# A change to a kernel

A Trainium2 kernel in raw Bass. Each change is traced through the code before it is run; then its result is given, and at the end why.

## The inputs

From the reference program:

~~~python
D_MODEL = 1024
BATCH = 1
SEQ = 256
DEPTH = 2
N_EVEN = (DEPTH + 1) // 2
N_ODD = DEPTH // 2
EPS = 1e-6
GDN_HEADS = D_MODEL // 256
GDN_DK = 128
GDN_DV = 128
GDN_CONV = 4
GDN_CHUNK = 64
SB_HEADS = D_MODEL // 128
SB_DH = 64
SB_BLOCK = 128
RET_HEADS = D_MODEL // 256
RET_DK = 256
RET_DV = 512
RET_CHUNK = 128
ROPE_BASE = 10000.0
FFN_HIDDEN = ((8 * D_MODEL // 3 + 255) // 256) * 256
GDN_QK = GDN_HEADS * GDN_DK
GDN_VW = GDN_HEADS * GDN_DV
SB_W = SB_HEADS * SB_DH
HYB_SPLITS = (GDN_QK, GDN_QK, GDN_VW, GDN_VW, GDN_HEADS, GDN_HEADS, SB_W, SB_W, SB_W)
HYB_IN = sum(HYB_SPLITS)
CONV_CH = 2 * GDN_QK + GDN_VW
MIX_W = GDN_VW + SB_W
RET_QK = RET_HEADS * RET_DK
RET_VW = RET_HEADS * RET_DV
RET_SPLITS = (RET_QK, RET_QK, RET_VW, RET_VW)
RET_IN = sum(RET_SPLITS)
MIX_WIDTH = D_MODEL
LRU_WIDTH = MIX_WIDTH // 2
LRU_BLOCKS = 8
LRU_BLOCK_DIM = LRU_WIDTH // LRU_BLOCKS
CONV_WIDTH = 4
LRU_C = 8.0
N_HEADS = 8
HEAD_DIM = (MIX_WIDTH - LRU_WIDTH) // N_HEADS
def setup_inputs(seed=0):
    out = dict(first_inputs(seed))
    for name, value in second_inputs(seed + 1).items():
        if name != "x":
            out[name + "_2"] = value
    return out
def setup_inputs(seed=0):
    import zlib
    import numpy as np
    out = dict(_drawn_inputs(seed))
    spreads = {}
    factors = {'sb_q_norm': 4.908,
     'sb_k_norm': 5.047,
     'lru_ba_2': 24.877,
     'lru_bx_2': 8.0,
     'cmp_pos_k_2': 33.556,
     'cmpk_b1_2': 50.342,
     'cmpk_b2_2': 64.0,
     'cmp_pos_v_2': 4.536,
     'cmpv_b1_2': 6.725,
     'cmpv_b2_2': 4.46,
     'gn_lru_g_2': 5.456,
     'gn_nsa_g_2': 5.116}
    for name, (base, spread) in spreads.items():
        noise = np.random.default_rng([zlib.crc32(name.encode()), seed]).standard_normal(out[name].shape)
        drawn = base * np.exp(spread * noise) if base else spread * noise
        out[name] = __import__('jax').numpy.asarray(drawn.astype(out[name].dtype))
    for name, factor in factors.items():
        out[name] = (out[name] * factor).astype(out[name].dtype)
    return out
~~~

## The kernel

This version passes the check below. Parts that the changes do not touch are left out, as marked.

~~~python
from contextlib import ExitStack
import numpy as np
import concourse.bass as bass
from concourse import mybir
F32 = mybir.dt.float32
F32R = mybir.dt.float32r
U32 = mybir.dt.uint32
ALU = mybir.AluOpType
AF = mybir.ActivationFunctionType
AX = mybir.AxisListType
P = 128
T = 256
# ... lines 13 to 23 left out
NEXP = 128
MIX_COLS = (12, 15, 0, 1, 2, 3, 13, 14, 8, 9, 10, 11, 4, 5, 6, 7)
UNIT = 1024
# ... lines 27 to 29 left out
def _place(table, items):
    at = 0
    for name, n in items:
        table[name] = (at, n)
        at += n
    return at
N_CST = _place(CST, [
# ... lines 37 to 43 stand in the diff
    [("bin", 16), ("conv", 16), ("convb", 4), ("ba", 4), ("bx", 4), ("lam", 4), ("gnl", 4), ("gnn", 4),
     ("posk", 32), ("posv", 32), ("b1k", 1), ("b2k", 1), ("b1v", 1)]])
# ... lines 46 to 50 left out
class Signal:
    def __init__(self, handle):
        self.handle, self.value, self.at, self.known = handle, 0, {}, False
    def up(self, name=None):
        self.value += 1
        if name is not None:
            self.mark(name)
        return self.handle, 1
# ... lines 59 to 61 left out
        self.at[name] = self.value
# ... lines 63 to 65 left out
    def now(self):
        assert self.value > 0
        return self.handle, self.value
class Trio:
    def __init__(self, name, make):
        self.pe, self.act, self.dve = (Signal(make(f"{name}_{e}")) for e in ("pe", "act", "dve"))
class Quiet:
    def then_inc(self, *a):
        return self
    def call(self, *a, **k):
# ... lines 76 to 82 stand in the diff
    def add(self, strand):
        self.live.append(strand)
    def run(self, steps):
        for _ in range(steps):
            if not self.live:
                return
            g = self.live.pop(0)
# ... lines 90 to 96 left out
        for _ in strand:
# ... lines 98 to 101 left out
def in_turn(*strands):
    strands = list(strands)
    while strands:
        for g in list(strands):
            try:
                next(g)
            except StopIteration:
                strands.remove(g)
                continue
            yield
# ... lines 112 to 117 left out
    def get(self, n, shape=None):
        for s in self.spans:
            if s[1] - s[0] >= n:
                v = self.buf[:, s[0]:s[0] + n]
                s[0] += n
                if shape:
                    names = "abcd"[:len(shape)]
                    v = v.rearrange(f"p ({' '.join(names)}) -> p {' '.join(names)}", **dict(zip(names, shape)))
                return v
        raise MemoryError(f"{n} words: {self.spans}")
# ... lines 128 to 132 left out
def bc(v, shape):
    return v.to_broadcast(list(shape))
def quarter(i):
    return slice(i * 128, (i + 1) * 128)
def heads4(v):
    return v.rearrange("p (h t) -> p h t", h=4)
def program(nc, dr, out):
    ctx = ExitStack()
    def sem(name):
        return ctx.enter_context(nc.semaphore(name))
    at = [nc.sbuf_base + (-nc.sbuf_base) % 32]
    def place(name, words, dt=F32, offset=None):
        if offset is None:
            offset = at[0]
            at[0] += 4 * words + (-4 * words) % 32
        return nc.alloc_sbuf_tensor_at(name, [P, words], dt, offset=offset)[:, :]
    o_g = at[0]
    gmem = place("gmem", 32768)
    hid = place("hid_r", 2 * FM * 256, F32R, o_g).rearrange("p (s k t) -> p s k t", s=2, k=FM)
    oT = place("ot_r", 2 * 16 * 256, F32R, o_g).rearrange("p (s k t) -> p s k t", s=2, k=16)
    alr = place("al_r", 3200, F32R, o_g)
    o_cr = at[0]
    cr = place("cr", 1024, F32R)
    crf = place("crf", 1024, F32, o_cr)
    o_xr = at[0]
# ... lines 158 to 181 stand in the diff
        return gmem[:, 32768 - 1024 * (i + 1):32768 - 1024 * i]
    def col(name, i=0, n=1):
        a = COL[name][0] + i
        return cols[:, a:a + n]
    def row(name, a=0, n=None):
        o, k = ROW[name]
        n = k if n is None else n
        return dr["rows"][o + a:o + a + n].partition_broadcast(P)
    def const(name, n=None):
# ... lines 191 to 197 stand in the diff
    ADDED = (7, 9)
    added = set()
    def add_plain(blocks):
        for m, q in blocks:
            (added if m in ADDED else plain).add(len(units))
            units.append((dr["ada_w"][0, m, q], UNIT))
    add_plain(FIRST)
    units += [(dr["hyb_qkv"][i], UNIT) for i in range(12)]
# ... lines 206 to 218 left out
    for l in range(2):
# ... lines 220 to 223 left out
        w_out2 = dr["w_out2"][l].rearrange("(k p) n -> k p n", p=P)
        for n in range(2):
            for i in range(2):
                scaled[len(units)] = [(512 * k, 512 * k + 512, col(f"gnl{l}", 2 * i + k)) for k in range(2)]
                units.append((dr["w_out2a"][l, n, i], UNIT))
        for k in range(4, 8):
            scaled[len(units)] = [(0, UNIT, col(f"gnn{l}", k - 4))]
# ... lines 231 to 237 stand in the diff
        return scaled.get(j, [(0, units[j][1], None)])
    halved = [j for j in range(NU) if j not in plain | added]
    place_of = {j: k for k, j in enumerate(halved)}
    def halves_of(j):
        n, k = units[j][1], place_of[j] % NSPLIT
# ... lines 243 to 254 left out
    W = Trio("unit", sem)
    X = Trio("main", sem)
    N = Trio("norm", sem)
    C = Trio("conv", sem)
    G = Trio("gdn", sem)
    K = Trio("stick", sem)
    A = Trio("ada", sem)
    R = Trio("ret", sem)
# ... lines 263 to 270 stand in the diff
    start_in, hyb_in, sh_in, rows_in = sem("start_in"), sem("hyb_in"), sem("sh_in"), sem("rows_in")
    col_in, x_in = sem("col_in"), sem("x_in")
    mod_in, nm1_in, ret_in = sem("mod_in"), sem("nm1_in"), sem("ret_in")
# ... lines 274 to 281 stand in the diff
    maskneg, sbmask, negtri, negones = (con[:, i, :] for i in range(4))
    alog, dtb, gdnn, sbq, sbk = M.get(4), M.get(4), M.get(128), M.get(64), M.get(64)
# ... lines 284 to 286 left out
    qkv = [M.get(1024, (4, 256)) for _ in range(3)]
# ... lines 288 to 308 left out
    g_, beta, gcs, gtot, eg, ekd, be = (gb[:, 8 * i:8 * i + 8] for i in range(7))
# ... lines 310 to 312 left out
    M = Room(gmem, [(2 * FM * 256, 32768 - 10240)])
# ... lines 314 to 317 left out
    M = Room(gmem, [(0, 32768 - 10240)])
# ... lines 319 to 329 left out
    rest = M.get(2048)
# ... lines 331 to 337 left out
    M = Room(gmem, [(0, 32768)])
# ... lines 339 to 343 left out
    cmpb = ccon[:, 0:240].rearrange("p (a h c) -> p a h c", a=2, h=8)
    cmpv, rmask = ccon[:, 240:242], ccon[:, 242:246]
# ... lines 346 to 364 left out
    nmx, smx, ivx = M.get(32, (2, 2, 8)), M.get(32, (2, 2, 8)), M.get(32, (2, 2, 8))
    gates = M.get(48, (2, 24))
# ... lines 367 to 381 stand in the diff
    slot = M.get(384, (3, 128))
    big = M.get(2048, (128, 16))
# ... lines 384 to 398 stand in the diff
    gabs = cr[:, 0:128].rearrange("p (s k n) -> p s k n", s=2, k=KD)
    def head(hh):
        return slice(64 * (hh // 4), 64 * (hh // 4) + 64), hh % 4
    lam8, lamt, qb8 = small_v[:, 76:84], small_v[:, 84:116], small_v[:, 116:124]
    rn, rt = small_v[:, 124:128], small_v[:, 128:132]
    BANKS = [(br, a, h0, 4 - 2 * a) for br, a in ((0, 1), (1, 1), (0, 0), (1, 0)) for h0 in range(0, 8, 4 - 2 * a)]
    def bank_of(st):
# ... lines 406 to 418 stand in the diff
    def order(s):
        bg = Weave()
        s["prologue"]()
        s["first_sums"]()
        for i, (m, q) in enumerate(FIRST):
# ... lines 424 to 590 left out
                s["ret_turn"](6 + k)
        bg.finish()
# ... lines 593 to 600 stand in the diff
    def mod_dst(m):
        return mod_rows[m // 2][0][:, 512 * (m % 2):512 * (m % 2) + 512]
# ... lines 603 to 610 left out
    def tensor_program(pe):
        n_unit = [0]
        drained = {}
        def claim(*banks):
            for b in banks:
                if b in drained:
                    pe.wait_ge(*drained.pop(b))
        def mm(o, pairs, first=True, final=True, skip=False):
            for i, (a, b) in enumerate(pairs):
                ins = pe.matmul(o, a, b, start=first and i == 0, stop=final and i == len(pairs) - 1,
                                skip_group_check=skip)
            return ins
# ... lines 623 to 631 left out
        def next_unit():
            j = n_unit[0]
            n_unit[0] += 1
            pe.wait_ge(*W.dve[j])
            return (j, *halves_of(j))
        def col_unit(o, src):
            j, hi, lo = next_unit()
            hi, lo = (v.rearrange("p (k n) -> p k n", k=KD) for v in (hi, lo))
            mm3(o, [(hi[:, k, :], lo[:, k, :], src[:, 0, k, :], src[:, 1, k, :])
                    for k in range(KD)]).then_inc(*W.pe.up(j))
        def wide_unit(b, src):
# ... lines 643 to 648 left out
            ins.then_inc(*W.pe.up(j))
# ... lines 650 to 1139 left out
        def att_scores(l, st):
            br, a, h0, nh, w_, _ = bank_of(st)
# ... lines 1142 to 1161 left out
        def att_values(l, st):
            br, a, h0, nh, _, last = bank_of(st)
# ... lines 1164 to 1196 left out
        def first_half(l, a, units_):
            for k, j, hi, lo in units_:
# ... lines 1199 to 1202 left out
                if a == 0:
                    ins.then_inc(*W.pe.up(j))
# ... lines 1205 to 1238 left out
        def scan(l):
            pe.wait_ge(sub_in[l], 32)
            for p in range(8):
# ... lines 1242 to 1244 left out
                for a in range(2):
                    for c in range(2):
                        ins = mm(bank(b)[:, quarter(2 * a + c)], [(pqT[:, 2 * p + c, quarter(a)], skT[:, c, :])])
                ins.then_inc(*X.pe.up(("ps", l, p)))
                drained[b] = X.act["ps", l, p]
                yield
# ... lines 1251 to 1279 stand in the diff
            col_unit(bank(e % 3)[:, 0:256], xr)
            drained[e % 3] = X.act["gelu", l, e]
        def peer_turn(l):
            claim(0, 1, 2, 3)
        def peer_v(l, e):
            c = e % 2
            if e == NEXP - 2:
                pe.wait_ge(*X.dve["c", l, NEXP - 1])
# ... lines 1288 to 1297 left out
            ins.then_inc(*W.pe.up(j))
# ... lines 1299 to 1301 left out
        order({"prologue": prologue, "first_sums": first_sums, "first_norm": first_norm, "modulate": modulate, "ada_norm": ada_norm, "qkv": qkv_, "conv": conv,
# ... lines 1303 to 1308 left out
               "cmp_values": cmp_values, "lru_gates": lru_gates, "lru_decay": lru_step, "lru_powers": lru_step,
               "lru_input": lru_step, "lru_scan": lru_step, "lru_y": lru_step, "lru_norm": lru_norm,
# ... lines 1311 to 1317 stand in the diff
        def f(o, a, func, **k):
            return act.activation(o, a, func, **k)
        def split(step=1):
            for j in ahead.to_split(step):
# ... lines 1322 to 1325 left out
                if k >= NSPLIT:
                    act.wait_ge(*W.pe[halved[k - NSPLIT]])
# ... lines 1328 to 1331 left out
                if c is None:
                    f(hi[:, a:b], raws[j % NRAW][:, a:b], AF.Copy).then_inc(*W.act.up(j))
                else:
                    f(hi[:, a:b], raws[j % NRAW][:, a:b], AF.Identity, scale=c).then_inc(*W.act.up(j))
# ... lines 1336 to 1340 left out
        def inverse_root(T_, name, v):
            act.wait_ge(*T_.dve[name, "var"])
            f(v, v, AF.Ln).then_inc(*T_.act.up())
            act.wait_ge(*T_.act.now)
            f(v, v, AF.Exp, scale=-0.5).then_inc(*T_.act.up((name, "root")))
        def softplus(T_, name, v, tmp):
# ... lines 1347 to 1349 left out
            f(a, a, AF.Exp, scale=-1.0).then_inc(*T_.act.up((name, "exp")))
            act.wait_ge(*T_.dve[name, "w"])
            f(q, w, AF.Ln).then_inc(*T_.act.up((name, "ln")))
        def hi_of(tag, dst, a, g, b):
            act.wait_ge(*N.pe[tag, "t", a, g])
            f(dst[:, 0, 4 * g:4 * g + 4, quarter(a)], bank(b).rearrange("p (k t) -> p k t", k=4),
              AF.Copy).then_inc(*N.act.up((tag, "hi", a, g)))
# ... lines 1357 to 1491 left out
        def stick():
            sq, sk, _ = sqkv
# ... lines 1494 to 1554 left out
        def ffn_gate(l, m):
            s_ = sg[:, m % 2, 0, :]
# ... lines 1557 to 1613 left out
        def mix_col(l, i):
# ... lines 1615 to 1620 left out
            for j in range(i - 3 if i == 15 else i - 1, i + 1):
                c = MIX_COLS[j]
                src = bank(j // 2 % 2)[:, 256 * (j % 2):256 * (j % 2) + 256]
                bias = col(f"bin{l}", c)
# ... lines 1625 to 1628 left out
                elif c < 12:
                    f(nqT[:, c - 8, :], src, AF.Identity, bias=qb8[:, 4 * l + c - 8:4 * l + c - 7],
                      scale=0.125).then_inc(*X.act.up(("col", l, j)))
# ... lines 1632 to 1637 left out
        def cmp_hidden(l):
            act.wait_ge(*S.pe["h", l])
            for i in range(2):
# ... lines 1641 to 1644 left out
                else:
                    act.wait_ge(*zeroed[l, "hv"])
                    f(hv4[:, :, :, 0:15], bc(h.unsqueeze(2), [64, 2, 4, 15]), AF.Gelu_apprx_tanh,
                      bias=col(f"b1v{l}")[r]).then_inc(*S.act.up(("h", l, 1)))
# ... lines 1649 to 1656 left out
        def lru_decay(l):
            for j, (dst, bias) in enumerate(((ra, "ba"), (ri, "bx"))):
                act.wait_ge(*L.pe["r", l, j])
                for m in range(4):
                    f(dst[:, m, :], PS[:, 4 + 2 * j + m // 2, 256 * (m % 2):256 * (m % 2) + 256], AF.Sigmoid,
                      bias=col(f"{bias}{l}", m)).then_inc(*L.act.up(("r", l, j) if m == 3 else None))
# ... lines 1663 to 1692 left out
        def att_exp(l, st):
            br, a, h0, nh, w_, _ = bank_of(st)
# ... lines 1695 to 1715 left out
        def nsa_turn(l, a):
            act.wait_ge(*S.dve["sum", l, a])
            if a == 0:
                act.wait_ge(*S.act["ss", l, 1])
            f(nscr, onsa[:, a, :], AF.Square, accum_out=rn[:, 2 + a:3 + a]).then_inc(*S.act.up(("ss", l, a)))
# ... lines 1721 to 1739 left out
        def peer_q(l, p, i):
            split()
            if i:
                act.wait_ge(*done())
                f(pqT[:, 2 * p:2 * p + 2, :], bank(p % 4).rearrange("p (m t) -> p m t", m=2),
                  AF.Copy).then_inc(*X.act.up(("pq", l, p)))
        def scan(l):
            for p in range(8):
                act.wait_ge(*X.pe["ps", l, p])
                for a in range(2):
                    f(sc2[a][:, 2 * p:2 * p + 2, :], bank(4 + p % 4)[:, 256 * a:256 * a + 256].rearrange(
                        "p (i k) -> p i k", i=2), AF.Copy).then_inc(*X.act.up(("ps", l, p) if a else None))
# ... lines 1752 to 1754 left out
        def router(l, a):
            for _ in range(16 * a + 2 + 8 + 12):
                yield
            act.wait_ge(*Q.dve["cv", l, a])
            gt = slot[:, 2, :].rearrange("p (h k) -> p h k", h=8)
            f(gt, gt, AF.Exp).then_inc(*Q.act.up(("gate", l, a)))
            yield
# ... lines 1762 to 1815 stand in the diff
            split()
            if e == NEXP - 8:
# ... lines 1818 to 1820 left out
        order({"prologue": prologue, "first_sums": first_sums, "first_norm": first_norm, "modulate": modulate, "ada_norm": ada_norm, "qkv": qkv_, "conv": conv,
# ... lines 1822 to 1828 left out
               "lru_input": lru_input, "lru_scan": lru_scan, "lru_y": lru_y, "lru_norm": lru_norm,
# ... lines 1830 to 1836 stand in the diff
        def ts(o, a, s1, s2, op0, op1=None):
            if op1 is None:
                return dve.tensor_scalar(o, a, s1, None, op0)
            return dve.tensor_scalar(o, a, s1, s2, op0, op1)
        def tt(o, a, b, op):
            return dve.tensor_tensor(o, a, b, op)
        def stt(o, a, s, b, op0, op1):
            return dve.scalar_tensor_tensor(out=o, in0=a, scalar=s, in1=b, op0=op0, op1=op1)
        def own(T_):
            dve.wait_ge(*T_.dve.now)
        def split(step=1):
            for j in ahead.to_split(step):
                hi, lo = halves_of(j)
                if j in whole:
                    dve.wait_ge(raw_in[j % NRAW], 16 * (j // NRAW + 1))
                    dve.wait_ge(*W.pe[halved[place_of[j] - NSPLIT]])
                    dve.tensor_copy(hi, raws[j % NRAW][:, 0:units[j][1]]).then_inc(*W.dve.up())
                    own(W)
                else:
                    dve.wait_ge(*W.act[j])
# ... lines 1857 to 1859 left out
                if c is None:
                    tt(lo[:, a:b], raws[j % NRAW][:, a:b], hi[:, a:b].bitcast(F32), ALU.subtract).then_inc(*W.dve.up(j))
                else:
                    stt(lo[:, a:b], raws[j % NRAW][:, a:b], c, hi[:, a:b].bitcast(F32), ALU.mult,
                        ALU.subtract).then_inc(*W.dve.up(j))
# ... lines 1865 to 1871 left out
        def root(T_, name, v, scale, eps):
            own(T_)
            ts(v, v, scale, eps, ALU.mult, ALU.add).then_inc(*T_.dve.up((name, "var")))
            dve.wait_ge(*T_.act[name, "root"])
            dve.reciprocal(v, v).then_inc(*T_.dve.up((name, "rstd")))
        def inverse_root(T_, name, v, scale, eps):
            own(T_)
            ts(v, v, scale, eps, ALU.mult, ALU.add).then_inc(*T_.dve.up((name, "var")))
            dve.wait_ge(*T_.act[name, "root"])
        def newton(T_, name, y, v, t):
            own(T_)
            dve.tensor_single_scalar(t.bitcast(U32), v.bitcast(U32), 1, ALU.logical_shift_right).then_inc(*T_.dve.up())
            own(T_)
            ts(y.bitcast(U32), t.bitcast(U32), -1.0, float(0x5f3759df), ALU.mult, ALU.add).then_inc(*T_.dve.up())
# ... lines 1886 to 2176 left out
        def stick():
            sq, sk, _ = sqkv
# ... lines 2179 to 2288 left out
        def ffn_product(l, m):
            s_ = sg[:, m % 2]
# ... lines 2291 to 2465 left out
        def att_exp(l, st):
            br, a, h0, nh, w_, _ = bank_of(st)
# ... lines 2468 to 2476 left out
        def att_values(l, st):
            br, a, h0, nh, _, last = bank_of(st)
# ... lines 2479 to 2588 left out
        def router(l, a):
# ... lines 2590 to 2594 left out
            tt(cand[:, :, 0:16], bc(s4[:, :, 0, 0:1], [P, 8, 16]), s4[:, :, 1, :], ALU.add).then_inc(*Q.dve.up())
            tt(cand[:, :, 16:72].rearrange("p h (a b) -> p h a b", a=7), bc(s4[:, :, 0, 1:8].unsqueeze(3), [P, 8, 7, 8]),
               bc(s4[:, :, 1, 0:8].unsqueeze(2), [P, 8, 7, 8]), ALU.add).then_inc(*Q.dve.up())
            yield
            tt(cand[:, :, 72:80], s4[:, :, 0, 8:16], bc(s4[:, :, 1, 0:1], [P, 8, 8]), ALU.add).then_inc(*Q.dve.up())
# ... lines 2600 to 2606 left out
            ts(hi, cf, -8.0, 0.0, ALU.add, ALU.max).then_inc(*Q.dve.up())
            ts(past, cf, -72.0, 0.0, ALU.add, ALU.max).then_inc(*Q.dve.up())
# ... lines 2609 to 2611 left out
            stt(ix, hi, 1.0, hi, ALU.min, ALU.add).then_inc(*Q.dve.up())
            own(Q)
            stt(jx, ix, -8.0, cf, ALU.mult, ALU.add).then_inc(*Q.dve.up())
            tt(hi, hi, past, ALU.add).then_inc(*Q.dve.up())
            own(Q)
            tt(cf, jx, past, ALU.subtract).then_inc(*Q.dve.up())
            f3 = sif.rearrange("p (h c) k -> p h c k", c=2)
            for c, src in ((0, hi), (1, cf)):
# ... lines 2620 to 2623 left out
                for g in range(2):
                    r = slice(64 * g, 64 * g + 64)
                    tt(big[:, r, :], bc(fl[:, r].unsqueeze(2), [P, 64, 16]), bc(i16.unsqueeze(1), [P, 64, 16]),
                       ALU.is_equal).then_inc(*Q.dve.up())
# ... lines 2628 to 2635 left out
                for g in range(2):
                    r = slice(64 * g, 64 * g + 64)
                    dve.tensor_reduce(slot[:, c, r], big[:, r, :], AX.X, ALU.add).then_inc(*Q.dve.up())
                    yield
            gt = slot[:, 2, :].rearrange("p (h k) -> p h k", h=8)
            own(Q)
            tt(gt, cv, bc(cv[:, :, 0:1], [P, 8, 16]), ALU.subtract).then_inc(*Q.dve.up(("cv", l, a)))
            yield
            dve.wait_ge(*Q.act["gate", l, a])
            dve.tensor_reduce(rsm[:, 0:8], gt, AX.X, ALU.add).then_inc(*Q.dve.up())
# ... lines 2646 to 2702 stand in the diff
            halve(l, 0)
            weigh(l, 1)
        def peer_v(l, e):
            if e + 2 < NEXP:
                weigh(l, e + 2)
            if e + 1 < NEXP:
# ... lines 2709 to 2712 left out
        order({"prologue": prologue, "first_sums": first_sums, "first_norm": first_norm, "modulate": modulate, "ada_norm": ada_norm, "qkv": qkv_, "conv": conv,
# ... lines 2714 to 2719 left out
               "cmp_values": cmp_values, "lru_gates": lru_gates, "lru_decay": lru_decay, "lru_powers": lru_powers,
               "lru_input": lru_input, "lru_scan": lru_scan, "lru_y": lru_y, "lru_norm": lru_norm,
# ... lines 2722 to 2728 stand in the diff
        def load():
            j = n_load[0]
            n_load[0] += 1
            if j >= NU:
                return
            if j >= NRAW:
                k = j - NRAW
# ... lines 2736 to 2750 stand in the diff
            for l in range(2):
                if j == base_v[l] - NEXP - 16:
# ... lines 2753 to 2762 stand in the diff
            sp.dma_start(out[128 * a:128 * a + 128, :], x[:, a, :]).then_inc(out_sem, 16)
        sp.wait_ge(out_sem, 32)
    def pool_program(pool):
        def load(dst, src, s):
            pool.dma_start(dst, src).then_inc(s, 16)
        load(cols, dr["cols"], col_in)
        load(cst0, dr["cst"][:, 0:512], start_in)
# ... lines 2770 to 2773 left out
        pool.wait_ge(*W.pe[15])
# ... lines 2775 to 2782 left out
        def aux(part):
            load(top(5 if part == 0 else 8), row("nm1" if part == 0 else "nf1"), nm1_in)
            for n in MOD_PARTS[part]:
                if n - MOD_PARTS[part][0] >= 2:
                    pool.wait_ge(*A.dve["bias", n - 2])
                else:
                    pool.wait_ge(*A.dve["zero", part])
# ... lines 2790 to 2792 left out
                for q in range(4):
                    u = 4 * n + q
                    if u - 4 * MOD_PARTS[part][0] >= NAUX:
                        pool.wait_ge(*A.dve["aux", u - NAUX])
# ... lines 2797 to 2805 left out
        for l in range(2):
# ... lines 2807 to 2815 left out
            pool.memset(kin, 0.0).then_inc(*zeroed.up((l, "kin")))
            pool.memset(lcb[:, :, 0:3], 0.0).then_inc(*zeroed.up())
            pool.memset(cscm, 0.0).then_inc(*zeroed.up((l, "pad")))
            pool.memset(kcT, 0.0).then_inc(*zeroed.up((l, "kc")))
            pool.memset(hvm, 0.0).then_inc(*zeroed.up((l, "hv")))
            load(wab, dr["lru_w"][l].rearrange("m p n -> p m n"), lru_in[l])
            pool.wait_ge(*X.act["col", l, 1])
            pool.wait_ge(*zeroed[l, "hv"])
            for i, (src, pos) in enumerate(((0, "posk"), (3, "posv"))):
                for g in range(2):
                    r = slice(64 * g, 64 * g + 64)
                    k4 = kv[r, src, :].rearrange("p (c l) -> p l c", l=16)
                    for half in range(2):
                        pb = bc(col(f"{pos}{l}", 16 * half, 16)[r].unsqueeze(2), [64, 16, 15])
                        if i + g + half:
                            pool.wait_ge(*kin_made.now)
                        pool.tensor_tensor(kin[r, i, 16 * half:16 * half + 16, 15 * g:15 * g + 15],
                                           k4[:, :, half:half + 15], pb,
                                           ALU.add).then_inc(*kin_made.up(l if i + g + half == 3 else None))
            load(alr[:, 0:3072], const("alibi0", 3072), att_in[l])
            load(ident_r, const("ident"), att_in[l])
# ... lines 2837 to 2846 stand in the diff
            load(l2g, row(f"l2g{l}"), ln2_in[l])
            load(l2b, row(f"l2b{l}"), ln2_in[l])
# ... lines 2849 to 2851 left out
    for s in [zeroed, kin_made] + [e for t in trios for e in (t.pe, t.act, t.dve)]:
        s.value, s.known = 0, True
    with ctx:
        block = ctx.enter_context(nc.Block())
        @block.sync
        def _(eng):
            sync_program(eng)
        @block.scalar
        def _(eng):
            scalar_program(eng)
        @block.vector
        def _(eng):
            vector_program(eng)
        @block.gpsimd
        def _(eng):
            pool_program(eng)
        @block.tensor
        def _(eng):
            tensor_program(eng)
def constants():
    c = np.zeros((P, N_CST), np.float32)
    def put(name, v):
        o, n = CST[name]
        c[:, o:o + n] = np.asarray(v, np.float32).reshape(P, n)
# ... lines 2876 to 2878 left out
    put("iota", np.tile(i, (P, 1)))
# ... lines 2880 to 2913 left out
    put("cmpb", cb)
# ... lines 2915 to 2920 stand in the diff
    return w.reshape(KD, P, n, P).transpose(2, 1, 0, 3).reshape(n, P, KD * P)
# ... lines 2922 to 2924 left out
def arrays_of(inp):
# ... lines 2926 to 2983 left out
    uv = np.empty((2, NEXP, P, 2, 1024), np.float32)
# ... lines 2985 to 3008 left out
def kernel(**inputs):
# ... lines 3010 to 3012 left out
    arrays, dr = {}, {}
    for name, a in arrays_of({k: np.asarray(v) for k, v in inputs.items()}).items():
        arrays[f"in_{name}"] = np.ascontiguousarray(a)
        dr[name] = nc.dram_tensor(f"in_{name}", a.shape, F32, kind="ExternalInput").ap()
# ... lines 3017 to 3020 left out
~~~

## The check

Each version is built for the chip and then run in the instruction-level simulator with its race detector on. The run must end, and the outputs must be finite and agree with the reference within bounds. A version can fail by a data race, a semaphore race, a deadlock, NaN or inf, wrong values, a read of memory that it has not written, or a refusal by the build. The simulator fills memory that was never written with NaN and refuses most reads of bytes that still belong to an earlier tile. The race detector takes semaphore waits and drains, with what follows from them, as order. Queue order serves between TensorE's matmuls and transposes, except in the row-tile case below; on another engine it does not order a compute instruction's write after an earlier compute instruction's read, whatever the distance. It also counts as data races, when nothing orders them, two engines on one PSUM bank and 32-partition quadrant, reads included; two matmuls from different row tiles of one tiling mode into one bank and quadrant; and two Pool instructions in which different Q7 cores both read or both write the same 16 partitions, the cores being counted from each operand's start partition. A wait on an engine's compute instruction covers its earlier compute instructions. Most reads of SBUF or PSUM bytes last written under another tensor's name are refused, padding included.

## Change 1, to the kernel above

~~~diff
--- before.py
+++ after.py
@@ -37,7 +37,7 @@
     ("ident", 128), ("ones", 128), ("iota", 128), ("tri", 128),
     ("maskneg", 128), ("sbmask", 128), ("negtri", 128), ("negones", 128), ("levels", 7 * 128),
     ("cos", 256), ("sin", 256), ("decay", 4 * 256),
-    ("alibi0", 8 * 128), ("alibi1", 8 * 256), ("cmpb", 2 * 8 * 15), ("cmpv", 2), ("rmask", 4), ("iota16", 16),
+    ("alibi0", 8 * 128), ("alibi1", 8 * 256), ("cmpb", 2 * 8 * 15), ("cmpv", 2), ("rmask", 4), ("iota16", 16), ("token", 2),
 ])
 N_COL = _place(COL, [("c", 8), ("hconv", 48)] + [
     (f"{n}{l}", k) for l in range(2) for n, k in
@@ -76,7 +76,7 @@
         return self
     wait_ge = matmul = transpose = activation = memset = tensor_tensor = tensor_scalar = preload_act_table_set = preload_act_table = call
     scalar_tensor_tensor = tensor_copy = reciprocal = tensor_reduce = bn_stats = bn_aggr = call
-    max = max_index = match_replace = tensor_single_scalar = tensor_tensor_scan = dma_start = call
+    max = max_index = match_replace = tensor_single_scalar = tensor_tensor_scan = dma_start = indirect_dma_start = call
 class Weave:
     def __init__(self):
         self.live = []
@@ -158,24 +158,21 @@
     xr = place("xr", 4096, F32R).rearrange("p (s k t) -> p s k t", s=2, k=KD)
     xrf = place("xrf", 4096, F32, o_xr)
     o_x = at[0]
-    xmem, ohr1 = place("xmem", 2048), place("oh_r1", 1024, F32R, o_x + 4096)
+    xmem = place("xmem", 2048)
     wr = place("wr", NSPLIT * 2048, F32R).rearrange("p (i s n) -> p i s n", i=NSPLIT, s=2)
     cst0, cols = place("cst0", 512), place("cols", N_COL)
     small_v = place("small", 144)
-    o_keep = at[0]
-    keepm, keepr = place("keep", 1024), place("keep_r", 1024, F32R, o_keep)
-    o_oh = at[0]
-    ohm, ohr0 = place("oh", 1024), place("oh_r0", 1024, F32R, o_oh)
+    keepm, ohm = place("keep", 1024), place("oh", 1024)
     rawm = place("raw", NRAW * UNIT)
     assert at[0] <= nc.sbuf_usable_end, (at[0], nc.sbuf_usable_end)
     PS = ctx.enter_context(nc.psum_tensor("psum", [P, 8, 512], F32))
     xs = nc.dram_tensor("xs", [P, 2048], F32, kind="Internal").ap()
-    gs = nc.dram_tensor("gs", [NEXP, P, 256], F32, kind="Internal").ap()
+    gts = [nc.dram_tensor(f"gt{l}", [NEXP * P * T, 1], F32, kind="Internal").ap() for l in range(2)]
     x = xmem.rearrange("p (a n) -> p a n", a=2)
     raws = [rawm[:, i * UNIT:(i + 1) * UNIT] for i in range(NRAW)]
     ident, ones, iota, tri = (cst0[:, quarter(i)] for i in range(4))
     cact, epsc = small_v[:, 132:140], small_v[:, 140:141]
-    gmat = gmem.rearrange("p (t e) -> p t e", t=T)
+    gel = gmem.rearrange("p (e t) -> p e t", e=NEXP)
     def bank(i, k=1):
         return PS[:, i, :] if k == 1 else PS[:, i:i + k, :]
     def top(i):
@@ -191,7 +188,6 @@
         o, k = CST[name]
         return dr["cst"][:, o:o + (n or k)]
     units, scaled, plain, whole = [], {}, set(), set()
-    BACK = list(range(NEXP - 4, NEXP)) + list(range(NEXP - 4))
     FIRST = [(m, q) for m in (2, 0, 3, 1) for q in range(4)]
     SECOND = [(m, q) for m in (4, 5) for q in range(4)]
     THIRD = [(m + i, q) for m in (6, 8) for q in range(4) for i in range(2)]
@@ -231,7 +227,7 @@
             units.append((w_out2[k], UNIT))
         units += [(dr["wq"][l, i], UNIT) for i in range(16)]
         units += [(dr["uv"][l][e, :, 0:1024], UNIT) for e in range(NEXP)]
-        units += [(dr["uv"][l][e, :, 1024:2048], UNIT) for e in BACK]
+        units += [(dr["uv"][l][e, :, 1024:2048], UNIT) for e in range(NEXP)]
     NU = len(units)
     base_v = [NU - 3 * NEXP - 43, NU - NEXP]
     def parts_of(j):
@@ -263,8 +259,7 @@
     S = Trio("nsa", sem)
     L = Trio("lru", sem)
     Q = Trio("route", sem)
-    Z = Trio("spread", sem)
-    trios = [W, X, N, C, G, K, A, R, S, L, Q, Z]
+    trios = [W, X, N, C, G, K, A, R, S, L, Q]
     raw_in = [sem(f"raw_in{i}") for i in range(NRAW)]
     aux_in = [sem(f"aux_in{i}") for i in range(NAUX)]
     bias_in = [sem("bias_in0"), sem("bias_in1")]
@@ -274,8 +269,9 @@
     cmp_in, lru_in, att_in, ln1_in, sub_in, ln2_in, xs_out = (
         [sem(f"{n}{l}") for l in range(2)] for n in ("cmp_in", "lru_in", "att_in", "ln1_in", "sub_in", "ln2_in", "xs_out"))
     zeroed, kin_made = Signal(sem("zeroed")), Signal(sem("kin_made"))
-    spilled = [sem(f"spilled{i}") for i in range(8)]
-    back_in = [sem(f"back_in{i}") for i in range(8)]
+    cleared = [sem(f"cleared{l}") for l in range(2)]
+    spread_out = [[sem(f"spread_out{l}{a}") for a in range(2)] for l in range(2)]
+    gate_in = [sem(f"gate_in{i}") for i in range(8)]
     out_sem = sem("out_sem")
     M = Room(gmem, [(0, 32768 - 4096)])
     con = M.get(11 * 128, (11, 128))
@@ -367,15 +363,17 @@
     gate3 = gates.rearrange("p a (h b) -> p a h b", b=3)
     ering, tring = [M.get(512) for _ in range(4)], [M.get(512) for _ in range(4)]
     nscr = M.get(512)
+    clear = M.get(1024)
     assert M.spans[0][0] <= 32768 - 2048
     my = gmem[:, 32768 - 2048:32768].rearrange("p (a n) -> p a n", a=2)
     l1g, l1b = crf, ohm
     M = Room(gmem, [(16384, 32768)])
-    skT, i16 = M.get(256, (2, 128)), M.get(16)
+    skT, i18 = M.get(256, (2, 128)), M.get(18)
+    i16, token = i18[:, 0:16], i18[:, 16:18]
     pqT = gmem[:, 0:4096].rearrange("p (i t) -> p i t", i=16)
     sc2 = [M.get(2048, (16, 128)) for _ in range(2)]
-    keep = keepm.rearrange("p (j t) -> p j t", j=4)
-    gate_hi = keepr[:, 512:768]
+    spot = keepm[:, 0:256].bitcast(U32).rearrange("p (a s) -> p a s", a=2)
+    worth = keepm[:, 256:512].rearrange("p (a s) -> p a s", a=2)
     sv, si, sif = M.get(256, (16, 16)), M.get(256, (16, 16)), M.get(256, (16, 16))
     cand = M.get(640, (8, 80))
     cv, ci = M.get(128, (8, 16)), M.get(256)
@@ -384,15 +382,11 @@
     rsm = M.get(16)
     siu = si.bitcast(U32)
     cu3 = ci[:, 0:128].bitcast(U32).rearrange("p (h k) -> p h k", h=8)
-    oh = [v.rearrange("p (j s n) -> p j s n", j=4, s=2) for v in (ohr0, ohr1)]
-    oha = cr.rearrange("p (i j n) -> p i j n", i=2, j=4)
-    ohaf = crf.rearrange("p (i j n) -> p i j n", i=2, j=4)
-    gel = [xmem[:, i * 256:(i + 1) * 256] for i in range(8)]
-    NGEL = 4
-    def spills(l, e):
-        return spilled[e % 8], 16 * ((16 if e % 8 < 4 else 15) * l + e // 8 + 1)
-    def reloads(l, q):
-        return back_in[q % 8], 16 * ((15 * l + q // 8) if q % 8 < 4 else (16 * l + q // 8 + 1))
+    grow = [xmem[:, i * 256:(i + 1) * 256] for i in range(8)]
+    def gel_of(e):
+        return gel[:, (e + 16) % 64 if e < 64 else e, :]
+    def gates_in(l, e):
+        return gate_in[e % 8], 16 * (16 * l + e // 8 + 1)
     xo = xrf[:, 0:2048].rearrange("p (a n) -> p a n", a=2)
     l2g, l2b = xrf[:, 2048:3072], ohm
     ccr = cr.rearrange("p (i s t) -> p i s t", i=2, s=2)
@@ -406,13 +400,11 @@
         br, a, h0, nh = BANKS[st]
         return br, a, h0, nh, 128 * (a + 1), st + 1 == len(BANKS) or BANKS[st + 1][0:2] != (br, a)
     pick, rest = [1.5, 1.0] * 8, [1.4] + [1.8, 1.0] * 4 + [0.8] + [1.2] * 12 + [0.7, 0.9, 2.0, 0.5]
-    spread_ = [1.7, 0.75] * 34
-    both = [v for i in range(68) for v in spread_[i:i + 1] + (pick + rest)[i:i + 1]]
-    costs = pick[-4:] + rest + both + spread_
+    costs = pick[-4:] + rest + pick + rest
     PACE, done_ = [], 0
     for e in range(NEXP):
         n = 0
-        while done_ + n < len(costs) and sum(costs[:done_ + n]) < sum(costs) * (e + 1) / (NEXP - 4):
+        while done_ + n < len(costs) and sum(costs[:done_ + n]) < sum(costs) * (e + 1) / 56:
             n += 1
         PACE.append(n)
         done_ += n
@@ -593,8 +585,7 @@
     def routing(s, l):
         yield from s["scan"](l)
         yield from s["router"](l, 0)
-        yield from in_turn(s["spread"](l, 0), s["router"](l, 1))
-        yield from s["spread"](l, 1)
+        yield from s["router"](l, 1)
     norms = {"hyb": (hy_h, hy_sh, hy_aa), ("ffn", 0): (ff_h, top(1), top(2)), "ret": (re_h, top(4), top(5)),
              ("ffn", 1): (ff_h, top(7), top(8))}
     mod_rows = [(hy_sh, 0), (hy_aa, 1)] + [(top(i), 2 + i) for i in range(4)]
@@ -1251,29 +1242,7 @@
                 yield
             yield
         def router(l, a):
-            for _ in range(16 * a + 2 + 8 + 12 + 1 + 1 + 1):
-                yield
-            claim(3)
-            pe.wait_ge(*Q.dve["slot", l, a])
-            for j in range(3):
-                ins = pe.transpose(bank(3)[:, quarter(j)], slot[:, j, :], ident)
-            ins.then_inc(*Q.pe.up(("slot", l, a)))
-            drained[3] = Q.dve["keep", l, a]
-            yield
-        def spread(l, a):
-            pe.wait_ge(*Q.dve["keep", l, a])
-            for i in range(34):
-                yield
-                if 0 < i < 33:
-                    g = (i - 1) % 2
-                    claim(4 + 2 * g, 5 + 2 * g)
-                    pe.wait_ge(*Z.dve["oh", l, a, i - 1])
-                    pe.wait_ge(*Z.act["oh", l, a, i - 1])
-                    for j in range(4):
-                        ins = mm(bank(4 + 2 * g + j // 2)[:, 256 * (j % 2):256 * (j % 2) + 256],
-                                 [(oha[:, g, j, :], oh[g][:, j].rearrange("p s n -> p (s n)"))])
-                    ins.then_inc(*Z.pe.up((l, a, i - 1)))
-                    drained[4 + 2 * g] = drained[5 + 2 * g] = Z.dve["g", l, a, i - 1]
+            for _ in range(16 * a + 2 + 8 + 12 + 1 + 1 + 1 + 1):
                 yield
         def peer_u(l, e):
             claim(e % 3)
@@ -1311,7 +1280,7 @@
                "att_scores": att_scores, "att_exp": att_exp, "att_turn": att_turn, "att_values": att_values,
                "mix_out_a": mix_out_a, "mix_sum_a": mix_sum_a, "nsa_turn": nsa_turn, "mix_half": mix_half, "mix_out": mix_out,
                "layer_norm": layer_norm, "peer_start": peer_start, "peer_q": peer_q, "scan": scan,
-               "router": router, "spread": spread, "peer_u": peer_u, "peer_turn": peer_turn, "peer_v": peer_v,
+               "router": router, "peer_u": peer_u, "peer_turn": peer_turn, "peer_v": peer_v,
                "peer_end": peer_end})
     def scalar_program(act):
         ahead = Ahead()
@@ -1762,54 +1731,20 @@
             yield
             yield
             yield
-        def spread(l, a):
-            act.wait_ge(*Q.dve["keep", l, a])
-            for i in range(34):
-                if i < 32:
-                    g = i % 2
-                    if i > 1:
-                        act.wait_ge(*Z.pe[l, a, i - 2])
-                    elif a:
-                        act.wait_ge(*Z.pe[l, 0, 30 + i])
-                    for j in range(4):
-                        tk = 128 * a + 4 * i + j
-                        f(ohaf[:, g, j, :], iota, AF.Square, bias=keep[:, 1, tk:tk + 1]).then_inc(*Z.act.up())
-                    act.wait_ge(*Z.act.now)
-                    f(oha[:, g, :, :], ohaf[:, g, :, :], AF.Relu, scale=-1.0,
-                      bias=1.0).then_inc(*Z.act.up(("oh", l, a, i)))
-                if i > 1:
-                    g, t4 = 4 + 2 * (i % 2), 128 * a + 4 * (i - 2)
-                    act.wait_ge(*Z.pe[l, a, i - 2])
-                    f(gmat[:, t4:t4 + 4, :].rearrange("p (b j) e -> p b j e", b=2),
-                      bank(g, 2).rearrange("p b (j s e) -> p b j s e", j=2, s=2)[:, :, :, 1, :],
-                      AF.Copy).then_inc(*Z.act.up(("g", l, a, i - 2)))
-                yield
-                yield
-        late = []
-        def spill(l):
-            e = late.pop()
-            act.wait_ge(*X.act["gelu", l, e])
-            if e < NEXP - 4:
-                act.dma_start(gs[e], gel[e % NGEL]).then_inc(spilled[e % 8], 16)
         def peer_u(l, e):
             split()
-            if late:
-                spill(l)
             act.wait_ge(*done())
-            if e == 0:
-                act.wait_ge(xs_out[l], 16)
-            if e >= NGEL:
-                act.wait_ge(*spills(l, e - NGEL))
-            f(gel[e % NGEL], bank(e % 3)[:, 0:256], AF.Gelu_apprx_tanh).then_inc(*X.act.up(("gelu", l, e)))
-            late.append(e)
+            if e == 64:
+                act.wait_ge(*Q.dve["spot", l, 1])
+                act.wait_ge(cleared[l], 16 * 32)
+            f(gel_of(e), bank(e % 3)[:, 0:256], AF.Gelu_apprx_tanh).then_inc(*X.act.up(("gelu", l, e)))
         def peer_turn(l):
-            late.pop()
             halve(l, 0)
         def halve(l, e):
             act.wait_ge(*X.dve["w", l, e])
             if e >= 2:
                 act.wait_ge(*W.pe[base_v[l] + e - 2])
-            f(ccr[:, e % 2, 0, :], gel[e % 8], AF.Copy).then_inc(*X.act.up(("c", l, e)))
+            f(ccr[:, e % 2, 0, :], grow[e % 8], AF.Copy).then_inc(*X.act.up(("c", l, e)))
         def peer_v(l, e):
             if e + 1 < NEXP:
                 halve(l, e + 1)
@@ -1830,7 +1765,7 @@
                "att_scores": att_scores, "att_exp": att_exp, "att_turn": att_turn, "att_values": att_values,
                "mix_out_a": mix_out_a, "mix_sum_a": mix_sum_a, "nsa_turn": nsa_turn, "mix_half": mix_half, "mix_out": mix_out,
                "layer_norm": layer_norm, "peer_start": peer_start, "peer_q": peer_q, "scan": scan,
-               "router": router, "spread": spread, "peer_u": peer_u, "peer_turn": peer_turn, "peer_v": peer_v,
+               "router": router, "peer_u": peer_u, "peer_turn": peer_turn, "peer_v": peer_v,
                "peer_end": peer_end})
     def vector_program(dve):
         ahead = Ahead()
@@ -2646,57 +2581,24 @@
             own(Q)
             dve.reciprocal(rsm[:, 8:16], rsm[:, 0:8]).then_inc(*Q.dve.up())
             own(Q)
-            tt(gt, gt, bc(rsm[:, 8:16].unsqueeze(2), [P, 8, 16]), ALU.mult).then_inc(*Q.dve.up())
+            tt(worth[:, a, :].rearrange("p (h k) -> p h k", h=8), gt, bc(rsm[:, 8:16].unsqueeze(2), [P, 8, 16]),
+               ALU.mult).then_inc(*Q.dve.up())
+            ts(slot[:, 1, :], slot[:, 1, :], 256.0, token[:, a:a + 1], ALU.mult, ALU.add).then_inc(*Q.dve.up())
             own(Q)
-            ts(slot[:, 1, :], slot[:, 1, :], -1.0, None, ALU.mult).then_inc(*Q.dve.up(("slot", l, a)))
-            yield
-            yield
-            dve.wait_ge(*Q.pe["slot", l, a])
-            dve.tensor_copy(keep[:, 0:2, quarter(a)],
-                            bank(3)[:, 0:256].rearrange("p (j t) -> p j t", j=2)).then_inc(*Q.dve.up())
-            dve.tensor_copy(gate_hi[:, quarter(a)], bank(3)[:, 256:384]).then_inc(*Q.dve.up())
-            own(Q)
-            tt(keep[:, 3, quarter(a)], bank(3)[:, 256:384], gate_hi[:, quarter(a)].bitcast(F32),
-               ALU.subtract).then_inc(*Q.dve.up(("keep", l, a)))
-            yield
-        def spread(l, a):
-            dve.wait_ge(*Q.dve["keep", l, a])
-            for i in range(34):
-                if i < 32:
-                    g = i % 2
-                    if i > 1:
-                        dve.wait_ge(*Z.pe[l, a, i - 2])
-                    elif a:
-                        dve.wait_ge(*Z.pe[l, 0, 30 + i])
-                    elif g:
-                        dve.wait_ge(xs_out[l], 16)
-                    for j in range(4):
-                        tk = slice(128 * a + 4 * i + j, 128 * a + 4 * i + j + 1)
-                        for s_, half in enumerate((gate_hi.bitcast(F32), keep[:, 3, :])):
-                            ts(oh[g][:, j, s_, :], iota, keep[:, 0, tk], half[:, tk], ALU.is_equal,
-                               ALU.mult).then_inc(*Z.dve.up(("oh", l, a, i) if j == 3 and s_ else None))
-                yield
-                if i > 1:
-                    t4 = 128 * a + 4 * (i - 2)
-                    g = 4 + 2 * (i % 2)
-                    dve.wait_ge(*Z.act["g", l, a, i - 2])
-                    d = gmat[:, t4:t4 + 4, :].rearrange("p (b j) e -> p b j e", b=2)
-                    tt(d, d, bank(g, 2).rearrange("p b (j s e) -> p b j s e", j=2, s=2)[:, :, :, 0, :],
-                       ALU.add).then_inc(*Z.dve.up(("g", l, a, i - 2)))
-                yield
+            stt(spot[:, a, :], slot[:, 0, :], 32768.0, slot[:, 1, :], ALU.mult,
+                ALU.add).then_inc(*Q.dve.up(("spot", l, a)))
+            yield
+            yield
+            yield
         def peer_u(l, e):
             split()
         def weigh(l, e):
-            if e < 4:
-                dve.wait_ge(*X.act["gelu", l, BACK[e]])
-            else:
-                dve.wait_ge(*reloads(l, e))
-            if e == 0:
-                own(Z)
-            tt(gel[e % 8], gel[e % 8], gmat[:, :, BACK[e]], ALU.mult).then_inc(*X.dve.up(("w", l, e)))
+            dve.wait_ge(*X.act["gelu", l, e])
+            dve.wait_ge(*gates_in(l, e))
+            tt(grow[e % 8], gel_of(e), grow[e % 8], ALU.mult).then_inc(*X.dve.up(("w", l, e)))
         def halve(l, e):
             dve.wait_ge(*X.act["c", l, e])
-            tt(ccr[:, e % 2, 1, :], gel[e % 8], ccr[:, e % 2, 0, :].bitcast(F32),
+            tt(ccr[:, e % 2, 1, :], grow[e % 8], ccr[:, e % 2, 0, :].bitcast(F32),
                ALU.subtract).then_inc(*X.dve.up(("c", l, e)))
         def peer_turn(l):
             weigh(l, 0)
@@ -2722,7 +2624,7 @@
                "att_scores": att_scores, "att_exp": att_exp, "att_turn": att_turn, "att_values": att_values,
                "mix_out_a": mix_out_a, "mix_sum_a": mix_sum_a, "nsa_turn": nsa_turn, "mix_half": mix_half, "mix_out": mix_out,
                "layer_norm": layer_norm, "peer_start": peer_start, "peer_q": peer_q, "scan": scan,
-               "router": router, "spread": spread, "peer_u": peer_u, "peer_turn": peer_turn, "peer_v": peer_v,
+               "router": router, "peer_u": peer_u, "peer_turn": peer_turn, "peer_v": peer_v,
                "peer_end": peer_end})
     def sync_program(sp):
         n_load = [0]
@@ -2736,15 +2638,17 @@
                 sp.wait_ge(*(X.dve["used", k] if k in added else (W.pe if k in plain else W.dve)[k]))
             src, n = units[j]
             sp.dma_start(raws[j % NRAW][:, 0:n], src).then_inc(raw_in[j % NRAW], 16)
-        def reload(l, e):
+        def gates(l, e):
             if e >= NEXP:
                 return
-            if e == 4:
-                sp.wait_ge(*Z.dve["g", l, 1, 31])
+            if e == 0:
+                sp.wait_ge(xs_out[l], 16)
+                for a in range(2):
+                    sp.wait_ge(spread_out[l][a], 16 * 128)
             if e >= 8:
                 sp.wait_ge(*X.dve["c", l, e - 8])
-            sp.wait_ge(*spills(l, BACK[e]))
-            sp.dma_start(gel[e % 8], gs[BACK[e]]).then_inc(back_in[e % 8], 16)
+            sp.dma_start(grow[e % 8], gts[l][e * P * T:(e + 1) * P * T].rearrange(
+                "(p t) n -> p (t n)", p=P)).then_inc(gate_in[e % 8], 16)
         for j in range(NRAW):
             load()
         for j in range(NU):
@@ -2753,10 +2657,10 @@
                     sp.wait_ge(*N.dve[("l1", l), "x", 1])
                     sp.dma_start(xs, xmem).then_inc(xs_out[l], 16)
                 if j == base_v[l] - 1:
-                    for e in range(4, 8):
-                        reload(l, e)
+                    for e in range(8):
+                        gates(l, e)
                 if base_v[l] < j < base_v[l] + NEXP:
-                    reload(l, j - base_v[l] + 7)
+                    gates(l, j - base_v[l] + 7)
             load()
         for a in range(2):
             sp.wait_ge(*N.dve[("l2", 1), "x", a])
@@ -2837,10 +2741,25 @@
             load(btok, row(f"btok{l}"), att_in[l])
             load(l1g, row(f"l1g{l}"), ln1_in[l])
             load(l1b, row(f"l1b{l}"), ln1_in[l])
+            pool.wait_ge(*kin_made[l])
+            pool.memset(clear, 0.0).then_inc(*zeroed.up((l, "clear")))
+            pool.wait_ge(*zeroed[l, "clear"])
+            for k in range(32):
+                if k > 1:
+                    pool.wait_ge(cleared[l], 16 * (k - 1))
+                load(gts[l].rearrange("(p w) n -> p (w n)", p=P)[:, 1024 * k:1024 * k + 1024], clear, cleared[l])
             pool.wait_ge(*N.dve[("l1", l), "x", 1])
             load(skT, dr["subk"][l].rearrange("c p k -> p c k"), sub_in[l])
-            load(i16, const("iota16"), sub_in[l])
-            pool.wait_ge(*Z.dve["g", l, 1, 31])
+            load(i18, const("iota16", 18), sub_in[l])
+            pool.wait_ge(cleared[l], 16 * 32)
+            for a in range(2):
+                pool.wait_ge(*Q.dve["spot", l, a])
+                for k in range(128):
+                    if k and k % 16 == 0:
+                        pool.wait_ge(spread_out[l][a], 16 * k)
+                    pool.indirect_dma_start(gts[l], bass.IndirectOffsetOnAxis(ap=spot[:, a, k:k + 1], axis=0),
+                                            worth[:, a, k:k + 1], None,
+                                            compute_op=ALU.add).then_inc(spread_out[l][a], 16)
             pool.wait_ge(*W.pe[base_v[l] - 1])
             pool.wait_ge(xs_out[l], 16)
             load(xrf[:, 0:2048], xs, ln2_in[l])
@@ -2915,6 +2834,7 @@
     put("cmpv", cv)
     put("rmask", i[:, None] // 32 == np.arange(4)[None, :])
     put("iota16", np.tile(np.arange(16), (P, 1)))
+    put("token", i[:, None] + 128 * np.arange(2)[None, :])
     return c
 def col_units(w):
     n = w.shape[1] // P
~~~

### Trace

1. Hunks in order.
- CST gains `("token", 2)` after `iota16`. `Quiet` gains `indirect_dma_start`.
- The aliases `ohr1`, `keepr`, `ohr0` go. `gs` becomes DRAM `gts[l]`, 128·128·256 words each. `gmat` becomes `gel`, all of gmem.
- `BACK` goes and the v units run from 0 to 127.
- Trio `Z`, `spilled`, `back_in` go; `cleared[l]`, `spread_out[l][a]`, `gate_in[8]` come.
- `clear` takes 1024 gmem words. `i18` replaces `i16`; `spot` and `worth` sit in `keep`; `grow` is eight slots of xmem.
- `PACE` and `routing` lose `spread`. PE loses the slot transposes and spread matmuls.
- ACT: `peer_u` writes `gel_of(e)`. DVE: the router makes `worth` and `spot`; `weigh` multiplies `gel_of(e)` into `grow`.
- SP: `gates` replaces `reload`. Pool: clears DRAM, then runs 256 accumulating indirect DMAs per layer.

2. Constants. `const("iota16", 18)` reads 18 columns; `token` follows `iota16` in the table, so columns 16 and 17 are the token numbers p and p+128. `sub_in` still counts two DMAs, 32. The shapes match.

3. Index arithmetic. `slot[:, 1, :]` becomes 256·j + t, then `spot` is 32768·i + 256·j + t. The largest value is 127·32768 + 127·256 + 255 = 4194303, below 2^24, so fp32 holds it exactly before the U32 write. The old spread put slot 1 on output partitions and slot 0 on the expert axis. `gts[l][e*P*T:(e+1)*P*T]` viewed `(p t)` gives the same meaning, with e from slot 0 and p from slot 1. An `own(Q)` stands between the `ts` and the `stt`. The values are right.

4. Yields. PE now yields 16a+26 times. ACT has 16a+22, one, then three. DVE ends with three yields where the old router had three. The engines stay level, and `PACE` spends all costs by about e = 55, so `("spot", l, 1)` is issued before the e = 64 wait.

5. Does `gel` overwrite live data? e = 0 uses slot 16, words 4096 to 4351; e = 47 slot 63; e = 48 slot 0, the start of `pqT`; e = 63 slot 15; e = 64 slot 64, word 16384. `pqT` is read by scan on PE, and ACT waits `X.pe["ps", l, p]` in scan, which comes first in the pace. From e = 64 the router room is overwritten, and ACT waits `Q.dve["spot", l, 1]`, the last router instruction, and `cleared[l]` at 512. Those lines close it. Where `clear` itself lies depends on left-out allocations, so an overlap with the router buffers cannot be shown.

6. `grow` reuse. SP waits `xs_out` and both `spread_out` totals of 2048 before e = 0, then waits `X.dve["c", l, e - 8]` from e = 8. That DVE instruction reads the slot last, and it waited for ACT's copy. `gates_in` is 16·(16l + e//8 + 1): e = 0 gives 16, e = 127 gives 256, layer 1 starts at 272. Each slot has its own semaphore and at most one load in flight, so no wait there is ambiguous. At j = base_v+1 SP waits on `("c", l, 0)`, which needs no later unit; no cycle appears.

7. Names. `grow` is read and written as xmem, `spot` and `worth` as keep, `clear` and `gel` as gmem; `ccr` is written as cr before its bitcast read. Each byte has its writer under the same name.

8. Spread. Could two accumulates touch one word while in flight? Within one DMA the 128 tokens differ. The Trainium skill's DMA page says an accumulate reads and later writes its destination with nothing holding the bytes, so two in-flight DMAs need distinct words. Slots are `(h k)` with k = 16, so DMAs 0 to 15 are one head, whose pairs are distinct. Before k = 16 Pool waits `spread_out` at 256, all earlier DMAs; before k = 112 it waits 1792. The a = 0 tail meets a = 1 over other tokens. By address this is ordered; a detector that took the whole of `gts[l]` for each scatter would object, and the code does not settle that.

9. Clear. `pool.wait_ge(*zeroed[l, "clear"])` orders the memset before the DMAs, and 32 pieces of 1024 cover 32768 words per partition. Now the loop:

`if k > 1: pool.wait_ge(cleared[l], 16 * (k - 1))`.

k = 0 and k = 1 issue with no wait. At k = 2 two DMAs are in flight on `cleared[l]`, which can reach 32, and the wait is for 16. At k = 16 sixteen have been issued, up to 256, and the wait is for 240. At k = 31 the value can reach 496 and the wait is for 480. The wait never asks for everything issued.

10. Is DMA k−2 known to be the one that meets the wait? Both DMAs increment the same semaphore. The Trainium skill's DMA page says each engine posts its own +1 as its share lands, that two in-flight DMAs sharing a semaphore can fill a count between them, and that one semaphore per in-flight slot is needed; it also says completion is not ordered by the issuing queue. So at k = 2 the 16 may come from DMA 0, DMA 1, or shares of both. No instruction between the two issues orders their increments. That is a wait different increments can meet. The data are harmless: the pieces are disjoint and the source constant, and the later wait for 512 covers all. The wait itself remains ambiguous. By contrast, the spread waits ask for every increment issued so far, and `gate_in` is one semaphore per slot.

11. Removed waits. With `spread` gone, `drained[4..7]` stay at scan's `X.act["ps"]` until the next claim, and `claim` skips absent keys. `xs_out` waits on ACT and DVE protected xmem writes now made only by SP, which waits it. Layer 1's rewrite of `worth` follows DVE's `gate_in` waits, which follow `spread_out`.

12. Weighing. Values, slots and reuse close by printed lines. The `cleared[l]` throttle leaves two DMAs on one semaphore and waits for a partial total, on every schedule, from k = 2 of layer 0, before any scatter. The scatter's overlap is a lesser doubt, as is the unseen place of `clear`. The forecast is a semaphore race at the clear loop; some chance of a pass remains if the detector takes one queue's increments as ordered.

Verdict before the run: it fails with a semaphore race (chance of passing: 32 in 100).

### Result

The version failed with a semaphore race.

~~~text
SemaphoreRace: Pool (I-13421) waits for semaphore $168 cleared0 >= 16, which can be met by Pool (I-13418) (incremented it to 16) and also by Pool (I-13419) (incremented it to 32): on hardware the wait may pass after either.
~~~

## Trying a fix

Steps 9 and 10 found it: I-13418 and I-13419 are the clears k = 0 and k = 1, either of which can meet `cleared0 >= 16` at k = 2. The wait must ask for every increment issued; waiting at even k for 16 * k keeps pairs in flight.

~~~diff
--- before.py
+++ after.py
@@ -2746,6 +2746,6 @@
             pool.wait_ge(*zeroed[l, "clear"])
             for k in range(32):
-                if k > 1:
-                    pool.wait_ge(cleared[l], 16 * (k - 1))
+                if k and k % 2 == 0:
+                    pool.wait_ge(cleared[l], 16 * k)
                 load(gts[l].rearrange("(p w) n -> p (w n)", p=P)[:, 1024 * k:1024 * k + 1024], clear, cleared[l])
             pool.wait_ge(*N.dve[("l1", l), "x", 1])
~~~

At k = 2 the wait is for 32, all that was issued, and so on to 480 at k = 30; the last two clears fall to the wait for 512. Later increments follow each wait on Pool, and each wait asks only for clears already issued before it, so no cycle arises. The first fault may have hidden two others: scatters in flight together on `gts[l]`, should the detector take the whole tensor, and the unseen place of `clear`. A pass is about even. Chance of passing: 52 in 100.

The patched version passed the check.

The pass confirms that the wait was the fault and that the whole-tensor scatter and the place of `clear`, the two doubts of the forecast, raise no objection; the patched version was not run on a chip. The patch cures the ambiguous wait. It gives up the sliding overlap of two clears: at each even k from 2 on, both clears of the pair before must have landed before the next pair starts. The sentence that the wait must ask for every increment issued is stricter than the rule: one semaphore for each of the two clears in flight, waited on before its next use, would also be unambiguous.

## Why change 1 failed

Among DMA increments on one semaphore, a wait is safe from one it did not count only if that increment is ordered after the wait or after the counted ones. The check applies this rule, and the skill's DMA page gives its ground. The clear loop is new; the removed spills had one semaphore per `e % 8`, waited on before its next use. On a chip the clears stay harmless: the wait for `16 * 32` covers all.

The trace in hindsight. Steps 9 and 10 decided it, by setting the total asked against the total issued.

Step 11 is false in "xmem writes now made only by SP". DVE's `weigh` also writes `grow[e % 8]`, which lies in xmem. It is ordered after SP's load by `gates_in(l, e)`, so the step's conclusion survives.

Step 5 left the place of `clear` open because its allocations are left out. Step 8's distinct pairs likewise rest on router lines partly left out.

To carry over. When a wait asks for less than has been issued on its semaphore, check that each increment it leaves out is ordered after the wait or after the increments it counts. Where neither holds for two DMAs in flight on one semaphore, the wait is ambiguous even where the data would be safe.
